# A change to a kernel

A Trainium2 kernel in raw Bass. Each change is traced through the code before it is run; then its result is given, and at the end why.

## The inputs

From the reference program:

~~~python
D_MODEL = 1024
BATCH = 1
SEQ = 256
DEPTH = 1
HEAD_DIM = 64
DSA_HEADS = 16
DSA_KV_DIM = 64
IDX_HEADS = 8
IDX_DIM = 32
DSA_TOPK = 256
NSA_HEADS = 16
NSA_KV_HEADS = 2
NSA_GROUP = NSA_HEADS // NSA_KV_HEADS
CMP_BLOCK = 32
CMP_STRIDE = 16
SEL_BLOCK = 64
SEL_TOPN = 4
WINDOW = 512
SSD_INNER = 2 * D_MODEL
SSD_HEAD_DIM = 64
SSD_HEADS = SSD_INNER // SSD_HEAD_DIM
SSD_GROUPS = 4
SSD_HPG = SSD_HEADS // SSD_GROUPS
SSD_STATE = 128
SSD_CONV_DIM = SSD_INNER + 2 * SSD_GROUPS * SSD_STATE
CONV_WIDTH = 4
SSD_CHUNK = 128
D_FF = 4 * D_MODEL
Q_BLOCK = 128
EPS = 1e-6
NEG = -1e30
IN_SPLITS = (DSA_HEADS * HEAD_DIM, DSA_KV_DIM, DSA_KV_DIM, IDX_HEADS * IDX_DIM, IDX_DIM, IDX_HEADS,
             NSA_HEADS * HEAD_DIM, 6 * NSA_KV_HEADS * HEAD_DIM, 3 * NSA_HEADS,
             SSD_INNER, SSD_CONV_DIM, SSD_HEADS, 3 * D_MODEL)
D_IN = sum(IN_SPLITS)
DEPTH_2 = 2
EPS_RMS = 1e-6
EPS_LN = 1e-5
W_CONV = D_MODEL
CONV_K = 31
W_POOL = D_MODEL
POOL_WINDOWS = (2, 4, 8, 16)
def setup_inputs(seed=0):
    out = dict(first_inputs(seed))
    for name, value in second_inputs(seed + 1).items():
        if name != "x":
            out[name + "_2"] = value
    return out
def setup_inputs(seed=0):
    import zlib
    import numpy as np
    out = dict(_drawn_inputs(seed))
    spreads = {}
    factors = {'dsa_q_norm': 8.0,
     'dsa_k_norm': 8.0,
     'nsa_q_norm': 8.0,
     'nsa_k_norm': 8.0,
     'nsa_cmp_pos': 8.0,
     'ssd_conv_b': 3.809,
     'ssd_d': 6.833,
     'ssd_norm_g': 5.202,
     'norm2_g': 3.207,
     'norm_even_2': 7.798,
     'conv_a_b_2': 61.642,
     'ln_a_g_2': 64.0,
     'ln_a_b_2': 64.0,
     'pool_b_2': 31.372,
     'pool_scale_2': 2.826,
     'norm_odd_2': 39.04,
     'conv_c_b_2': 36.08,
     'b_rg_2': 195.674,
     'b_ig_2': 64.0,
     'final_norm_2': 23.088}
    for name, (base, spread) in spreads.items():
        noise = np.random.default_rng([zlib.crc32(name.encode()), seed]).standard_normal(out[name].shape)
        drawn = base * np.exp(spread * noise) if base else spread * noise
        out[name] = jnp.asarray(drawn.astype(out[name].dtype))
    for name, factor in factors.items():
        out[name] = (out[name] * factor).astype(out[name].dtype)
    return out
~~~

## The kernel

This version passes the check below. Parts that the changes do not touch are left out, as marked.

~~~python
from contextlib import ExitStack
import concourse.bass as bass
from concourse import mybir
F32 = mybir.dt.float32
F32R = mybir.dt.float32r
ALU = mybir.AluOpType
ACT = mybir.ActivationFunctionType
AX = mybir.AxisListType
P = 128
S = 256
NT = S // P
D = 1024
KD = D // P
HD = 64
NEG = -1e30
MARK = -3e38
TOPK = 64
SCALE = HD ** -0.5
N_CMP = 15
SSD_H = 32
FFC = 4 * D // P
LRU_H = 12
CONV_K = 31
WINDOWS = (2, 4, 8, 16)
RING = 5
HIS = 3
AHEAD = 2
TOK = 408
TOK_IW, TOK_NG, TOK_DT, TOK_DV, TOK_VS, TOK_VW = 0, 8, 56, 88, 152, 280
COLUMNS = [("norm1", 8), ("dq_g", 1), ("dk_g", 1), ("nq_g", 1), ("nk_g", 3), ("cmp_pos", 64),
# ... lines 31 to 34 left out
AT, _n = {}, 0
for _name, _w in COLUMNS:
    AT[_name] = _n
    _n += _w
NCOLS = _n
PHASES = [("iq", 2, 8), ("ik", 1, 8), ("dk", 1, 8), ("kc", 1, 8), ("vc", 1, 8), ("ks", 1, 8), ("kw", 1, 8),
          ("dq", 8, 8), ("nq", 8, 8), ("xbc", 24, 8), ("sz", 16, 8), ("mg", 24, 8),
          ("br_dsa", 8, 8), ("br_nsa", 8, 8), ("br_ssd", 8, 16), ("w_out", 8, 8),
          ("ff1", 32, 8), ("ff2", 8, 32), ("val_glu", 16, 8), ("b_val", 8, 8), ("b_gate", 8, 8),
          ("a_gate", 8, 8), ("pool", 8, 2), ("even_yb", 8, 8), ("even_ya", 8, 8), ("xr", 12, 8), ("gate", 12, 8),
          ("odd_out", 8, 12)]
ON_VECTOR = {"br_dsa", "br_nsa", "br_ssd", "w_out", "ff1", "ff2", "even_yb", "even_ya", "xr", "odd_out"}
TWICE = {"xbc", "sz", "a_gate", "b_gate", "gate"}
LATE_TAG = {"iq": "h0u", "ik": "h0u", "dk": "h0u", "kc": "h0u", "vc": "h0u", "ks": "h0u", "kw": "h0u", "val_glu": "h2u"}
HEAD = [("job", "iq", 0), ("job", "iq", 1), ("job", "ik", 0), ("job", "dk", 0), ("job", "kc", 0), ("job", "vc", 0),
        ("job", "ks", 0), ("job", "kw", 0)]
LATE = HEAD + [("job", "val_glu", j) for j in range(6)]
GAIN = {"h0u": "norm1", "y": "ssd_g", "h1": "norm2", "h2u": "even_g", "h3u": "odd_g"}
ADDED_BY = {"h1": "w_out", "h2u": "ff2", "h3u": "even_ya"}
HF_ROUND = {0: 0, 2: 1, 3: 2, 4: 3}
PLAIN = {"b_val", "pool"}
XT, HH, HL, DQ, NQ, SZ, XB, MGA, MGB, XD = 0, 8, 16, 24, 32, 40, 56, 80, 88, 96
KCP, DK, KC, VC, KS, KW = 40, 44, 45, 46, 47, 48
WTOK, HF0 = 56, 69
WCMP = 80
RL, IDX = 96, 100
IQ, IKZ = 112, 114
XW, HST = 112, 116
HF = 116
FFH, FFL, FFR, FFS = 24, 56, 88, 92
UB, VA, TA, AC, GA, GB, BV, DP, YA, YB, YAL, YBL, SQ = 24, 33, 41, 49, 57, 65, 73, 82, 90, 98, 106, 33, 114
XC, U2, WG, H3L, GG, LA, W1, H3H, LYH, LYL = 24, 36, 48, 84, 60, 72, 96, 108, 36, 72
ARENA = 124
def schedule():
    out = []
    jobs = {name: [("job", name, i) for i in range(n)] for name, n, _ in PHASES}
    def squared(q, projections, tag=None):
        for c, job in enumerate(projections):
            if tag and c >= 1:
                out.append(("lo", tag, c - 1))
            out.extend([job, ("nsq", q, c)])
            if tag:
                out.append(("split", tag, c))
            if c >= 1:
                out.append(("nsum", q, c - 1))
        if tag:
            out.append(("lo", tag, 7))
# ... lines 82 to 88 left out
    for n, job in enumerate(HEAD):
# ... lines 90 to 106 left out
    for n, job in enumerate(jobs["dq"] + jobs["nq"]):
# ... lines 108 to 150 left out
    for n, job in enumerate(wide):
# ... lines 152 to 178 left out
        if j >= 2:
            out.append(("split", "ff", j - 2))
    squared(2, jobs["ff2"], "h2u")
    out.append(("pads",))
    pool, a_gate, even_yb = jobs["pool"], jobs["a_gate"], jobs["even_yb"]
    val_glu, b_val = jobs["val_glu"], jobs["b_val"]
    first = val_glu[0:6]
    for i in range(8):
        first += [b_val[i]] + val_glu[6 + 10 * i // 8:6 + 10 * (i + 1) // 8]
    normed = {0: (0, 1, 2), 1: (3, 4, 5), 2: (6, 7)}
    LATE_EVEN, done = val_glu[0:6], -1
    conv = 0
    for n, job in enumerate(first + a_gate + jobs["b_gate"] + pool):
        out.append(job)
        if job == val_glu[0]:
            out += [("nsum", 2, 7), ("norm", 2)]
        if len(LATE_EVEN) > done:
            if done >= 0:
                out += [("scale", LATE_EVEN[done])] + [("hf", 2, c) for c in normed.get(done, ())]
                out += [("split", "h2", c) for c in normed.get(done, ())]
            done += 1
            if done == 5:
                out.append(("scale", LATE_EVEN[5]))
                done += 1
        if n >= 5 and conv < 32:
            out.append(("econv", conv))
            conv += 1
            if conv in (10, 18, 26):
                out += [("lnm", conv // 8 * 2 - 2), ("lnm", conv // 8 * 2 - 1)]
        if job[1] == "b_val":
            out.append(("winsum", job[2]))
        elif job[1] == "pool" and job[2] >= 2:
            out.append(("split", "yb", job[2] - 2))
    out += [("split", "yb", 6), ("split", "yb", 7)]
    assert conv == 32
    out += [("lnm", 6), ("lnm", 7), ("ln",)] + [("lsq", c) for c in range(8)]
    out += even_yb[0:2] + [("lnv",)] + even_yb[2:4]
# ... lines 216 to 235 left out
    gate = jobs["gate"]
# ... lines 237 to 259 left out
    order = [s for s in out if s[0] == "job"]
# ... lines 261 to 270 left out
    out = final
    assert len(set(out)) == len(out)
    return out
def psum_tenants(steps):
    turns = {"proj": [], "score": [], "turn": [], "pv": [], "mean": []}
    where = {}
    def add(group, key, readers):
        where[key] = (group, len(turns[group]))
        turns[group].append(readers)
    for s in steps:
        k = s[0]
        if k == "job":
            add("proj", s, "D" if s[1] in ON_VECTOR else "AD" if s[1] in TWICE else "A")
        elif k in ("tok", "cmp_mm", "idx", "st"):
            add("score", s, "A")
        elif k in ("sA", "pA", "cbt"):
            add("score", s, "D")
        elif k == "rgi":
            add("score", s, "AD")
        elif k == "qm":
            if s[1] == 0:
                add("mean", ("qroot",), "A")
        elif k == "uA":
            add("score", s, "A")
        elif k in ("vcmp", "pT", "sB", "btr"):
# ... lines 296 to 302 left out
        elif k in ("norm", "acum", "ynorm"):
# ... lines 304 to 311 left out
def program(nc, x_t, w_stream, w_tok, w_cmp, w_rgi, cols, rows, out):
# ... lines 313 to 315 left out
    blocks, first = {}, {}
    at = 0
    order = [s for s in steps if s[0] == "job"]
    for s in order:
        n = next(k for name, _, k in PHASES if name == s[1])
        first[s], blocks[s] = at, n
# ... lines 322 to 332 left out
    with ExitStack() as ctx:
        def sb(name, shape):
            return ctx.enter_context(nc.sbuf_tensor(name, shape, F32))
        def psum(name, shape):
            return ctx.enter_context(nc.psum_tensor(name, shape, F32))
        sems = {}
        def sem(name):
            if name not in sems:
                sems[name] = ctx.enter_context(nc.semaphore(name))
            return sems[name]
        def under(name, shape, back):
            return nc.alloc_sbuf_tensor_at(name, shape, F32R, offset=nc.sbuf_base - back)
# ... lines 345 to 348 left out
        ring_hi = ctx.enter_context(nc.sbuf_tensor("ring_hi", [P, HIS, 8, P], F32R))
# ... lines 350 to 388 left out
        half = sb("half", [P, 172])
# ... lines 390 to 393 left out
        bank = {"proj": [psum(f"p_proj{i}", [P, 512]) for i in range(3)],
                "score": [psum(f"p_score{i}", [P, 512]) for i in range(2)],
                "turn": [psum("p_turn", [P, 512])]}
# ... lines 397 to 403 left out
        read = {(g, e): sem(f"{g}_read_{'act' if e == 'A' else 'dve'}") for g in turns for e in "AD"}
        w_in = [sem(f"w_in{i}") for i in range(RING)]
        def A(c, n=1):
            return arena[:, c, :] if n == 1 else arena[:, c:c + n, :]
        def R(c):
            return arena_r[c // 4][:, c % 4, :]
        def flat(c, n):
            return arena[:, c:c + n, :].rearrange("p c s -> p (c s)")
# ... lines 412 to 415 left out
        xd = [flat(XD + 8 * t, 8) for t in range(NT)]
        xw, hst = flat(XW, 4), flat(HST, 8)
        ub = flat(UB, 9)[:, 0:8 * (S + 30)].rearrange("p (c s) -> p c s", c=8)
        wrgi = flat(WG, 12).rearrange("p (h m n) -> p h m n", h=12, m=2)
        bv = flat(BV, 9)[:, 0:8 * (S + 16)].rearrange("p (c s) -> p c s", c=8)
        def col(name, i=0):
            return par[:, AT[name] + i:AT[name] + i + 1]
        def gate_of(j):
            if j < 16:
                return A((MGA if j < 8 else MGB) + j % 8)
            return [kk_w[:, 0, 0, :], kk_w[:, 0, 1, :], kk_w[:, 1, 0, :], kk_w[:, 1, 1, :],
                    caus[:, 0, :], caus[:, 1, :], sqb[:, 1, :], root[:, 1, :]][j - 16]
        def lru_sum(h):
            at = (bank["turn"] + bank["pv"] + bank["score"])[h // 2 % 4]
            return at[:, S * (h % 2):S * (h % 2) + S]
        def slot(key):
            g, n = where[key]
            return bank[g][n % slots[g]][:, 0:256 if g == "mean" else 512]
        def turn(key):
            return where[key][1]
        def readers_done(eng, key):
            g, n = where[key]
            prev = n - slots[g]
            if prev >= 0:
                for e in turns[g][prev]:
                    eng.wait_ge(read[g, e], sum(e in r for r in turns[g][:prev + 1]))
        def was_read(eng, key, reader="A"):
            g, n = where[key]
            eng.wait_ge(read[g, reader], sum(reader in r for r in turns[g][:n + 1]))
# ... lines 445 to 459 left out
        def source_count(tag, c):
            return c + 1 + (8 * HF_ROUND[int(tag[1])] if tag[0] == "h" else 0)
# ... lines 462 to 469 left out
        def on_gpsimd(u):
            if unit_of[u] in ("br_dsa", "dq", "nq", "val_glu", "b_gate", "a_gate", "even_yb", "xr", "gate"):
                return True
            if unit_of[u] in ("xbc",):
                return hi_turn[u] % 3 > 0
            return hi_turn[u] % 2 == 0
# ... lines 476 to 479 left out
        def remainder(eng, u):
            eng.wait_ge(sem("w_hi_ready"), hi_turn[u])
            return eng.tensor_tensor(ring_lo[:, u % RING, :, :].rearrange("p k n -> p (k n)"),
                                     ring[:, u % RING, :, :].rearrange("p k n -> p (k n)"),
                                     ring_hi[:, hi_slot[u], :, :].rearrange("p k n -> p (k n)").bitcast(F32),
                                     ALU.subtract)
        def part_remainder(eng, tag, c):
            src, hi, lo, _, _ = parts[tag]
            eng.wait_ge(sem(f"hi_{tag}"), c + 1)
            return eng.tensor_tensor(lo(c), src(c), hi(c).bitcast(F32), ALU.subtract)
        qn = [(A(DK), S, 52), (A(KS), S, 54), (A(KW), S, 55),
              (kcr[:, 0, :, :].rearrange("p g n -> p (g n)"), 64, 53)]
        def soft(i):
            if i < 16:
                return i // 8, i % 8, kk_d[:, :, :], DQ, dmask, TOK_DV, None
            u, kind = (i - 16) // 2, (i - 16) % 2
            t, c = u // 8, u % 8
            g = c // 4
            kk = (kk_w if kind else kk_s)[:, g, :, :]
            return t, c, kk, NQ, caus, (TOK_VW if kind else TOK_VS) + 64 * g, kind + 1
        CONSTS, ZEROS, IKZ_ZEROS = 5 + 4 * 16, 21, 17
        SMALL_ZEROS = 14
        block = ctx.enter_context(nc.Block())
        @block.sync
        def _(sp_eng):
# ... lines 505 to 507 left out
            for u in range(n_units):
# ... lines 509 to 511 left out
                if u >= RING:
                    sp_eng.wait_ge(filled["proj"], used[u - RING])
                if u == first["job", "even_ya", 5] // 8:
                    sp_eng.wait_ge(sem("yaf_ready"), 8)
                    sp_eng.dma_start(flat(WG, 12), w_rgi).then_inc(sem("wrgi_in"), 16)
                sp_eng.dma_start(ring[:, u % RING, :, :].rearrange("p k n -> p (k n)"),
                                 w_stream[u]).then_inc(w_in[u % RING], 16)
            for c in range(0, 8, 2):
                sp_eng.wait_ge(sem("hf_ready"), 8 * HF_ROUND[4] + c + 2)
                sp_eng.dma_start(out[:, c:c + 2, :], arena[:, HF + c:HF + c + 2, :]).then_inc(sem("stored"), 16)
            sp_eng.wait_ge(sem("stored"), 64)
        @block.gpsimd
# ... lines 524 to 526 left out
            def note(semaphore):
                n = str(semaphore.name)
                counts[n] = counts.get(n, 0) + 1
                last[:] = [semaphore, counts[n]]
            def settle():
                if last:
                    pool.wait_ge(*last)
                    last.clear()
            def link(ins):
                ins.then_inc(sem("pool_chain"), 1)
                note(sem("pool_chain"))
                settle()
            n = [0]
            def const(ins):
                ins.then_inc(consts, 1)
                note(consts)
                n[0] += 1
# ... lines 544 to 603 left out
                    remainder(pool, s[1]).then_inc(sem("w_lo_pool"), 1); note(sem("w_lo_pool"))
# ... lines 605 to 609 left out
                    pool.memset(ub[:, :, 0:30], 0.0).then_inc(sem("pads_ready"), 1); note(sem("pads_ready"))
                    pool.memset(bv[:, :, 0:16], 0.0).then_inc(sem("pads_ready"), 1); note(sem("pads_ready"))
# ... lines 612 to 616 left out
                        pool.wait_ge(sem("pads_ready"), 2)
# ... lines 618 to 629 left out
        def _(act):
            act.dma_start(row[:, :], rows).then_inc(sem("row_in"), 16)
            counts, last = {}, []
            def note(semaphore):
                n = str(semaphore.name)
                counts[n] = counts.get(n, 0) + 1
                last[:] = [semaphore, counts[n]]
            def settle():
                if last:
                    act.wait_ge(*last)
                    last.clear()
            def link(ins):
                ins.then_inc(sem("act_chain"), 1)
                note(sem("act_chain"))
                settle()
            def take(key):
                act.wait_ge(filled[where[key][0]], turn(key) + 1)
                return slot(key)
# ... lines 648 to 650 left out
            for s in steps:
# ... lines 652 to 675 left out
                elif k == "cmp_mm":
# ... lines 677 to 682 left out
                    act.activation(kcr[0:64, 1, :, 0:N_CMP], v_cmp, ACT.Copy)\
                        .then_inc(read["score", "A"], 1); note(read["score", "A"])
                elif k == "qsq":
                    i = s[1]
                    ps = take(s)
                    act.activation(root[:, i % 2, 0:qn[i][1]], ps[:, 0:qn[i][1]], ACT.Sqrt, bias=small[:, 0:1])\
                        .then_inc(read["pv", "A"], 1); note(read["pv", "A"])
                elif k == "idx":
                    i = s[1]
# ... lines 692 to 695 left out
                    act.activation(arena[:, RL + 2 * (i % 2):RL + 2 * (i % 2) + 2, 0:kl], ps, ACT.Relu)\
                        .then_inc(read["score", "A"], 1); note(read["score", "A"])
                elif k == "vcmp":
                    ps = take(s)
                    for b in range(2):
                        for g in range(2):
                            for h in range(2):
                                r = 32 * (2 * b + h)
                                ins = act.activation(vcl[r:r + N_CMP, 2 * b + g, 64 * h:64 * h + 64],
                                                     ps[32 * g:32 * g + N_CMP, 0:64], ACT.Copy)
                    ins.then_inc(read["turn", "A"], 1); note(read["turn", "A"])
                elif k == "qroot":
                    ps = take(s)
# ... lines 709 to 715 left out
                elif k == "pT":
                    act.activation(pct[:, s[1], :], take(s), ACT.Copy).then_inc(read["turn", "A"], 1)
                elif k == "sE":
                    i = s[1]
# ... lines 720 to 727 left out
                elif k == "sB":
# ... lines 729 to 733 left out
                    act.activation(sbuf_t[:, i % 2, 0:256 * (t + 1)], ps[:, 0:256 * (t + 1)], ACT.Copy)\
                        .then_inc(read["turn", "A"], 1); note(read["turn", "A"])
                elif k == "sC" and s in where:
                    i = s[1]
                    t, c, _, q, _, _, _ = soft(i)
                    act.wait_ge(sem("pv_done"), i + 1)
                    act.activation(A(q + c)[:, P * t:P * t + P], slot(s)[:, 0:P], ACT.Copy)\
                        .then_inc(read["pv", "A"], 1); note(read["pv", "A"])
                elif k == "xsilu":
                    j = s[1]
                    was_read(act, ("job", "xbc", j), "D")
                    if j >= 1:
                        act.wait_ge(sem("silu_done"), j)
                    act.activation(xth, A(XB + j), ACT.Tanh).then_inc(sem("xtanh"), 1); note(sem("xtanh"))
                elif k == "btr":
                    ps = take(s)
                    act.activation(bmt[:, :, :].rearrange("p g n -> p (g n)"), ps, ACT.Copy)\
                        .then_inc(read["turn", "A"], 1); note(read["turn", "A"])
                elif k == "st":
                    g = s[1]
                    ps = take(s)
                    act.activation(hst[:, 512 * g:512 * g + 512], ps, ACT.Copy).then_inc(read["score", "A"], 1); note(read["score", "A"])
                elif k == "uE":
                    i = s[1]
# ... lines 758 to 765 left out
                    if t == 1:
                        if i >= 10:
                            act.wait_ge(sem("pv_done"), 48 + i - 1)
                        ins = act.activation(sbuf_t[:, i % 2, :], ps, ACT.Exp)
                    ins.then_inc(read["score", "A"], 1); note(read["score", "A"])
                    settle()
                    act.activation(l, l, ACT.Exp, scale=-1.0).then_inc(sem("l_ready"), 1); note(sem("l_ready"))
                elif k == "wsplit":
                    u = s[1]
                    act.wait_ge(w_in[u % RING], 16 * (u // RING + 1))
                    if hi_before[u] is not None:
                        act.wait_ge(filled["proj"], used[hi_before[u]])
                    act.activation(ring_hi[:, hi_slot[u], :, :].rearrange("p k n -> p (k n)"),
                                   ring[:, u % RING, :, :].rearrange("p k n -> p (k n)"), ACT.Copy)\
# ... lines 780 to 802 left out
                elif k == "ynorm":
                    ps = take(s)
                    act.activation(root[:, 0, :], ps, ACT.Sqrt, bias=small[:, 3:4], scale=0.5).then_inc(read["mean", "A"], 1); note(read["mean", "A"])
                elif k == "lsq":
                    c = s[1]
                    act.wait_ge(sem("lsub"), c + 1)
                    act.activation(A(SQ + c), A(AC + c), ACT.Square).then_inc(sem("lsq_ready"), 1); note(sem("lsq_ready"))
                elif k == "lnv":
                    ps = take(s)
                    act.activation(root[:, 0, :], ps, ACT.Sqrt, bias=small[:, 1:2]).then_inc(read["mean", "A"], 1); note(read["mean", "A"])
                elif k == "lnout":
                    c = s[1]
                    act.wait_ge(sem("ln_z"), c + 1)
                    link(act.activation(A(AC + c), A(AC + c), ACT.Identity, bias=half[:, 8 + c:9 + c],
                                        scale=half[:, c:c + 1]))
                    act.activation(A(SQ + c), A(AC + c), ACT.Tanh).then_inc(sem("ln_tanh"), 1); note(sem("ln_tanh"))
                elif k == "uroot":
                    h = s[1]
                    act.wait_ge(sem("u_ready"), h + 1)
                    act.activation(A(U2 + h), A(U2 + h), ACT.Sqrt).then_inc(sem("usqrt"), 1); note(sem("usqrt"))
                elif k == "ysq":
                    c = s[1]
                    was_read(act, ("uB", 8 + c // 2), "D")
                    if c == 0:
                        act.wait_ge(read["proj", "D"], gate_reads[15])
                    if c >= 3:
                        act.wait_ge(sem("ysum_done"), c - 2)
                    act.activation(th[:, c % 3, :], A(XB + c), ACT.Square).then_inc(sem("ysq_ready"), 1); note(sem("ysq_ready"))
# ... lines 831 to 836 left out
                elif k == "rgi":
# ... lines 838 to 844 left out
                    act.activation(A(U2 + h), rg, ACT.Tanh, bias=half[:, 40 + h:41 + h],
                                   scale=half[:, 40 + h:41 + h]).then_inc(sem("u_ready"), 1); note(sem("u_ready"))
                    act.activation(A(LA + h), rg, ACT.Exp, bias=half[:, 160 + h:161 + h],
                                   scale=half[:, 160 + h:161 + h]).then_inc(read["score", "A"], 1); note(read["score", "A"])
                elif k == "job" and s[1] not in ON_VECTOR:
                    _, name, j = s
                    if s in LATE:
                        act.wait_ge(sem("scaled"), LATE.index(s) + 1)
                    else:
                        act.wait_ge(filled["proj"], filled_at[s])
                    ps = slot(s)[:, 0:S]
                    done = read["proj", "A"]
                    if name == "pool":
                        act.activation(A(HF + j), ps, ACT.Identity, bias=half[:, 56 + j:57 + j],
                                       scale=col("pool_s", j)).then_inc(done, 1); note(done)
                    elif name == "iq":
                        act.activation(A(IQ + j), ps, ACT.Copy).then_inc(done, 1); note(done)
                    elif name == "ik":
                        act.wait_ge(sem("zeros"), IKZ_ZEROS)
                        for a in range(4):
                            ins = act.activation(ikz[32 * a:32 * a + 32, a, :], ps[32 * a:32 * a + 32, :], ACT.Copy)
                        ins.then_inc(done, 1); note(done)
                    elif name in ("dk", "kc", "vc", "ks", "kw"):
                        to = {"dk": DK, "kc": KC, "vc": VC, "ks": KS, "kw": KW}[name]
                        act.activation(A(to), ps, ACT.Copy).then_inc(done, 1); note(done)
                    elif name in ("dq", "nq"):
                        n = j if name == "dq" else 8 + j
                        act.activation(A((DQ if name == "dq" else NQ) + j), ps, ACT.Copy)
                        if n >= 2:
                            act.wait_ge(sem("qm_done"), n - 1)
                        act.activation(sqb[:, n % 2, :], ps, ACT.Square).then_inc(done, 1); note(done)
                    elif name == "xbc":
                        act.activation(A(XB + j), ps, ACT.Identity, scale=half[:, 64 + 4 * j + 3:65 + 4 * j + 3],
                                       bias=col("ssd_cb", j)).then_inc(done, 1); note(done)
                    elif name == "mg":
                        if j >= 16:
                            was_read(act, ("sA", 47), "D")
                        act.activation(gate_of(j), ps, ACT.Tanh, scale=0.5).then_inc(done, 1); note(done)
                    elif name == "val_glu":
                        c = j // 2
                        if j % 2 == 0:
                            act.activation(A(VA + c), ps, ACT.Copy, scale=0.5).then_inc(done, 1); note(done)
                        else:
                            act.activation(A(TA + c), ps, ACT.Tanh, scale=0.5).then_inc(done, 1); note(done)
                    elif name == "b_val":
                        if j == 0:
                            act.wait_ge(sem("pads_ready"), 2)
                        act.activation(A(DP + j), ps, ACT.Copy)
                        act.activation(bv[:, j, 16:16 + S], ps, ACT.Copy, scale=1.0 / WINDOWS[j // 2]).then_inc(done, 1); note(done)
                    elif name in ("sz", "a_gate", "b_gate", "gate"):
                        b = ths[0]
                        ths[0] += 1
                        if b >= 3:
                            act.wait_ge(read["proj", "D"], gate_reads[b - 3])
                        act.activation(th[:, b % 3, :], ps, ACT.Tanh, scale=0.5).then_inc(done, 1); note(done)
        @block.vector
        def _(dve):
            counts, last = {}, []
            def note(semaphore):
                n = str(semaphore.name)
                counts[n] = counts.get(n, 0) + 1
                last[:] = [semaphore, counts[n]]
            def settle():
                if last:
                    dve.wait_ge(*last)
                    last.clear()
            def link(ins):
                ins.then_inc(sem("dve_chain"), 1)
                note(sem("dve_chain"))
                settle()
            def pair(ins):
                ins.then_inc(sem("dve_chain"), 1)
                note(sem("dve_chain"))
                dve.wait_ge(sem("dve_chain"), counts[str(sem("dve_chain").name)] - 1)
            def take(key):
                dve.wait_ge(filled[where[key][0]], turn(key) + 1)
                return slot(key)
            zeros = [0]
            def fill(ap, value):
                dve.memset(ap, value).then_inc(sem("zeros"), 1)
                note(sem("zeros"))
                zeros[0] += 1
# ... lines 927 to 944 left out
            for s in steps:
# ... lines 946 to 989 left out
                elif k == "scale":
                    job = s[1]
                    dve.wait_ge(filled["proj"], filled_at[job])
                    ps = slot(job)[:, 0:S]
                    dve.tensor_tensor(ps, ps, rinv[:, :], ALU.mult).then_inc(sem("scaled"), 1); note(sem("scaled"))
                elif k == "ffr":
                    j = s[1]
                    job = ("job", "ff1", j)
                    dve.wait_ge(filled["proj"], filled_at[job])
                    if j >= 4:
                        dve.wait_ge(sem("ffs_ready"), j - 3)
                    dve.scalar_tensor_tensor(out=A(FFR + j % 4), in0=slot(job)[:, 0:S], scalar=0.0, in1=rinv[:, :],
                                             op0=ALU.max, op1=ALU.mult)\
                        .then_inc(read["proj", "D"], 1); note(read["proj", "D"])
                elif k == "mgr":
                    j = s[1]
# ... lines 1006 to 1130 left out
                elif k == "pA":
# ... lines 1132 to 1137 left out
                    dve.tensor_tensor(e, ps, r.unsqueeze(2).to_broadcast([P, 16, N_CMP]), ALU.mult)\
                        .then_inc(read["score", "D"], 1); note(read["score", "D"])
                    settle()
                    link(dve.tensor_tensor(e, e, cneg[:, t, 0:N_CMP].unsqueeze(1).to_broadcast([P, 16, N_CMP]),
# ... lines 1142 to 1145 left out
                elif k == "pB":
# ... lines 1147 to 1155 left out
                    if t == 1:
                        dve.wait_ge(filled["turn"], turn(("pT", 0)) + 1)
                    dve.tensor_tensor(pc[:, :, 0:N_CMP], e, crow[:, 2, :].unsqueeze(2).to_broadcast([P, 16, N_CMP]),
                                      ALU.mult).then_inc(sem("pc_ready"), 1); note(sem("pc_ready"))
                elif k == "sA":
# ... lines 1161 to 1165 left out
                    if i >= 4:
                        dve.wait_ge(filled["turn"], turn(("sB", i - 4)) + 1)
                    for h in range(2):
                        n = 32 * t + (0 if gate is None else 16) + 2 * c + h
                        ins = dve.tensor_tensor_reduce(out=x[:, h, :], in0=ps[:, h, :], in1=mask[:, t, 0:kl],
                                                       scale=nrq[:, n:n + 1], scalar=-MARK, op0=ALU.add, op1=ALU.min,
                                                       accum_out=srow[:, i % 4, 2 + h:3 + h])
                    ins.then_inc(read["score", "D"], 1); note(read["score", "D"])
                elif k == "sR":
                    i = s[1]
# ... lines 1176 to 1183 left out
                elif k in ("xconv", "oconv"):
# ... lines 1185 to 1190 left out
                    else:
                        dve.wait_ge(filled["proj"], filled_at[job])
                        link(dve.tensor_tensor(ps[:, 0:S], ps[:, 0:S], rinv[:, :], ALU.mult))
                        link(dve.tensor_scalar(dst, ps[:, 0:S], col("odd_cw", 4 * j + 3), col("odd_cb", j),
                                               ALU.mult, ALU.add))
                    for tap in range(3):
# ... lines 1197 to 1200 left out
                        if tap < 2:
                            link(ins)
                    ins.then_inc(read["proj", "D"], 1); note(read["proj", "D"])
                elif k == "xsilu":
                    j = s[1]
# ... lines 1206 to 1208 left out
                elif k == "xtr":
# ... lines 1210 to 1212 left out
                    dve.tensor_tensor(
                        xd[t][:, 512 * q:512 * q + 512].rearrange("p (h e) -> p h e", h=8),
                        ps[:, :].rearrange("p (h e) -> p h e", h=8),
                        sp[:, 5, 32 * t + 8 * q:32 * t + 8 * q + 8].unsqueeze(2).to_broadcast([P, 8, 64]),
                        ALU.mult).then_inc(read["turn", "D"], 1); note(read["turn", "D"])
                elif k == "cbt":
                    ps = take(s).rearrange("p (g i) -> p g i", g=4)
                    dve.tensor_tensor(cbt[:, s[1], :].rearrange("p (g i) -> p g i", g=4), ps,
                                      upper[:, :].unsqueeze(1).to_broadcast([P, 4, P]), ALU.mult)\
                        .then_inc(read["score", "D"], 1); note(read["score", "D"])
                elif k == "uB":
                    i = s[1]
# ... lines 1225 to 1227 left out
                    if i == 0:
                        dve.wait_ge(read["proj", "D"], gate_reads[15])
                    for cc in range(2):
                        c = 2 * hq + cc
                        xs = A(XB + c)[:, P * t:P * t + P]
                        ins = dve.scalar_tensor_tensor(out=ps[:, P * cc:P * cc + P], in0=xs, scalar=col("ssd_d", c),
                                                       in1=ps[:, P * cc:P * cc + P], op0=ALU.mult, op1=ALU.add)
                    link(ins)
                    for cc in range(2):
                        c = 2 * hq + cc
                        ins = dve.tensor_tensor(A(XB + c)[:, P * t:P * t + P], ps[:, P * cc:P * cc + P],
                                                A(SZ + c)[:, P * t:P * t + P], ALU.mult)
                    ins.then_inc(read["pv", "D"], 1); note(read["pv", "D"])
                elif k == "ynorm":
                    was_read(dve, s)
                    link(dve.reciprocal(rin, root[:, 0, :]))
                elif k == "econv":
                    c, eighth = s[1] // 8 * 2, s[1] % 8
                    sums = (bank["score"] + bank["turn"] + bank["pv"])[c // 2]
                    if s[1] == 0:
                        was_read(dve, ("uA", 15))
                    if eighth == 0:
                        was_read(dve, ("job", "val_glu", 2 * c + 3))
                        if c == 0:
                            dve.wait_ge(sem("pads_ready"), 2)
                        for cc in (c, c + 1):
                            pair(dve.scalar_tensor_tensor(out=ub[:, cc, 30:30 + S], in0=A(TA + cc), scalar=1.0,
                                                          in1=A(VA + cc), op0=ALU.add, op1=ALU.mult))
                        for cc in (c, c + 1):
                            pair(dve.tensor_scalar(sums[:, S * (cc - c):S * (cc - c) + S], ub[:, cc, 0:S],
                                                   col("even_cw", CONV_K * cc), col("even_cb", cc),
                                                   ALU.mult, ALU.add))
                    for tap in range(4 * eighth + (eighth == 0), min(4 * eighth + 4, CONV_K)):
                        if tap == CONV_K - 1:
                            settle()
                        for cc in (c, c + 1):
                            acc = sums[:, S * (cc - c):S * (cc - c) + S]
                            ins = dve.scalar_tensor_tensor(out=A(AC + cc) if tap == CONV_K - 1 else acc,
                                                           in0=ub[:, cc, tap:tap + S],
                                                           scalar=col("even_cw", CONV_K * cc + tap), in1=acc,
# ... lines 1268 to 1272 left out
                elif k == "ln":
                    ps = take(s)
                    for c in range(8):
                        dve.tensor_tensor(A(AC + c), A(AC + c), ps, ALU.subtract).then_inc(sem("lsub"), 1); note(sem("lsub"))
                    settle()
                    dve.nop().then_inc(read["mean", "D"], 1); note(read["mean", "D"])
                elif k == "lnv":
                    was_read(dve, s)
                    link(dve.reciprocal(rin, root[:, 0, :]))
                    for c in range(8):
                        dve.tensor_tensor(A(AC + c), A(AC + c), rin, ALU.mult).then_inc(sem("ln_z"), 1); note(sem("ln_z"))
                elif k == "lnout":
                    c = s[1]
                    dve.wait_ge(sem("ln_tanh"), c + 1)
                    link(dve.scalar_tensor_tensor(out=A(SQ + c), in0=A(SQ + c), scalar=1.0, in1=A(AC + c),
                                                  op0=ALU.add, op1=ALU.mult))
                    dve.scalar_tensor_tensor(out=A(SQ + c), in0=A(SQ + c), scalar=0.5, in1=A(GA + c),
                                             op0=ALU.mult, op1=ALU.mult)\
                        .then_inc(sem("yaf_ready"), 1); note(sem("yaf_ready"))
                elif k == "lw":
                    h = s[1]
                    was_read(dve, ("rgi", h))
                    ig = slot(("rgi", h))[:, S:2 * S]
                    link(dve.scalar_tensor_tensor(out=ig, in0=ig, scalar=1.0, in1=A(XC + h), op0=ALU.add, op1=ALU.mult))
                    dve.scalar_tensor_tensor(out=A(W1 + h), in0=A(LA + h), scalar=1.0, in1=ig,
                                             op0=ALU.add, op1=ALU.mult).then_inc(read["score", "D"], 1); note(read["score", "D"])
                elif k == "scanout":
                    h = s[1]
                    dve.wait_ge(read["proj", "D"], gate_reads[32 + h])
                    dve.scalar_tensor_tensor(out=A(GG + h), in0=lru_sum(h), scalar=0.25, in1=A(GG + h),
                                             op0=ALU.mult, op1=ALU.mult)\
# ... lines 1304 to 1309 left out
                elif k == "job" and s[1] in ("sz", "a_gate", "b_gate") or k == "gact":
                    if k == "gact":
                        s = s[1]
                    to = {"sz": SZ, "a_gate": GA, "b_gate": GB, "gate": GG}[s[1]] + s[2]
                    b = ths[0]
                    ths[0] += 1
                    was_read(dve, s)
                    if s[1] == "sz" and s[2] == 0:
                        dve.wait_ge(sem("kk_ready"), 4)
                    dve.scalar_tensor_tensor(out=A(to), in0=th[:, b % 3, :], scalar=1.0, in1=slot(s)[:, 0:S],
                                             op0=ALU.add, op1=ALU.mult).then_inc(read["proj", "D"], 1)
                    note(read["proj", "D"])
                elif k == "job" and s[1] == "pool":
                    j = s[2]
                    was_read(dve, s)
                    dve.scalar_tensor_tensor(out=A(GB + j), in0=A(HF + j), scalar=0.5, in1=A(GB + j),
                                             op0=ALU.mult, op1=ALU.mult)\
                        .then_inc(sem("ybf_ready"), 1); note(sem("ybf_ready"))
                elif k == "job" and s[1] in ON_VECTOR and s[1] not in ("ff1", "xr"):
                    _, name, j = s
                    dve.wait_ge(filled["proj"], filled_at[s])
                    ps = slot(s)[:, 0:S]
                    done = read["proj", "D"]
                    mine = sum("D" in r for r in turns["proj"][:turn(s) + 1])
                    if name == "br_dsa":
                        dve.wait_ge(sem("mg_ready"), j + 1)
                        dve.tensor_tensor(A(MGA + j), ps, A(MGA + j), ALU.mult).then_inc(done, 1); note(done)
                    elif name in ("br_nsa", "br_ssd"):
                        dve.wait_ge(sem("mg_ready"), (9 if name == "br_nsa" else 17) + j)
                        dve.tensor_tensor(sqb[:, 0, :], ps, gate_of((8 if name == "br_nsa" else 16) + j), ALU.mult).then_inc(done, 1); note(done)
                        dve.wait_ge(done, mine)
                        ins = dve.tensor_tensor(A(MGA + j), A(MGA + j), sqb[:, 0, :], ALU.add)
                        if name == "br_nsa":
# ... lines 1343 to 1345 left out
                    else:
                        dve.tensor_tensor(A(XT + j), A(XT + j), ps, ALU.add).then_inc(done, 1); note(done)
                        dve.wait_ge(done, mine)
        @block.tensor
        def _(pe):
            pe.wait_ge(sem("zeros"), SMALL_ZEROS)
            seen = set()
            for s in steps:
# ... lines 1354 to 1367 left out
                elif k == "tok":
# ... lines 1369 to 1372 left out
                    for c in range(8):
                        pe.wait_ge(sem("hf_ready"), c + 1)
                        mm = pe.matmul(slot(s)[:, 0:TOK], A(HF0 + c)[:, P * t:P * t + P], wtok[:, c, :],
                                       start=(c == 0), stop=(c == 7))
                    mm.then_inc(filled["score"], 1)
                elif k == "acum":
                    readers_done(pe, s)
# ... lines 1380 to 1385 left out
                elif k == "cmp_mm":
# ... lines 1387 to 1389 left out
                    for v in range(2):
                        for m in range(16):
                            mm = pe.matmul(slot(s)[0:64, 256 * v:256 * v + 2 * N_CMP], wcmp[:, v, m, :],
                                           kcp[:, v, m, :, :].rearrange("p g n -> p (g n)"),
                                           start=(m == 0), stop=(m == 15))
                    mm.then_inc(filled["score"], 1)
                elif k == "qsq":
                    i = s[1]
# ... lines 1398 to 1400 left out
                    pe.matmul(slot(s)[:, 0:w], mean_h[:, :], th[:, i % 2, 0:w], start=True, stop=True)\
                        .then_inc(filled["pv"], 1)
                elif k == "idx":
                    i = s[1]
# ... lines 1405 to 1409 left out
                    pe.matmul(ps, A(IQ + m)[:, P * t:P * t + P], ikz[:, 2 * pair:2 * pair + 2, 0:kl],
                              start=True, stop=True).then_inc(filled["score"], 1)
                elif k == "vcmp":
                    readers_done(pe, s)
                    was_read(pe, ("cmp_mm",))
                    pe.transpose(slot(s)[0:64, 0:64], kcr[0:64, 1, :, :].rearrange("p g n -> p (g n)"),
                                 ident[0:64, 0:64]).then_inc(filled["turn"], 1)
                elif k == "qm":
                    n = s[1]
# ... lines 1419 to 1426 left out
                elif k == "pA":
# ... lines 1428 to 1430 left out
                    for c in range(8):
                        mm = pe.matmul(slot(s)[:, 64 * c:64 * c + 64], A(NQ + c)[:, P * t:P * t + P],
                                       kk_c[:, c // 4, :, :].rearrange("p h n -> p (h n)"), start=True, stop=True)
                    mm.then_inc(filled["score"], 1)
                elif k == "pT":
                    t = s[1]
                    readers_done(pe, s)
                    pe.wait_ge(sem("pc_ready"), t + 1)
                    for m in range(4):
                        mm = pe.transpose(slot(s)[:, P * m:P * m + P],
                                          pc[:, 4 * m:4 * m + 4, :].rearrange("p h n -> p (h n)"), ident[:, :])
                    mm.then_inc(filled["turn"], 1)
                elif k == "sA":
                    i = s[1]
# ... lines 1445 to 1452 left out
                    pe.matmul(ps, A(q + c)[:, P * t:P * t + P], kk[:, :, 0:kl], start=True, stop=True)\
                        .then_inc(filled["score"], 1)
                elif k == "sB":
                    i = s[1]
# ... lines 1457 to 1459 left out
                    for kt in range(t + 1):
                        for h in range(2):
                            n = 2 * kt + h
                            mm = pe.transpose(slot(s)[:, P * n:P * n + P],
                                              sbuf_s[:, i % 4, 256 * h + P * kt:256 * h + P * kt + P], ident[:, :])
                    mm.then_inc(filled["turn"], 1)
                elif k == "sC":
                    i = s[1]
# ... lines 1468 to 1603 left out
                                pe.wait_ge(sem("w_lo_pool" if on_gpsimd(u) else "w_lo_dve"), lo_turn[u])
# ... lines 1605 to 1611 left out
def kernel(**inputs):
# ... lines 1613 to 1618 left out
    (dq, dk, dv, iq, ik, iw, nq, nkv, ng, sz, xbc, dt, mg) = [w[:, cuts[i]:cuts[i + 1]] for i in range(13)]
    kc, vc, ks, vs, kw, vw = [nkv[:, 128 * i:128 * i + 128] for i in range(6)]
    def tiles(m):
        K, N = m.shape
        return m.reshape(K // 128, 128, N // 128, 128).transpose(2, 0, 1, 3)
    even = a["w_in_even_2"][0]
    val, glu, a_gate, b_val, b_gate = [even[:, 1024 * i:1024 * i + 1024] for i in range(5)]
# ... lines 1626 to 1629 left out
        "xbc": tiles(xbc), "sz": tiles(sz), "mg": tiles(mg),
        "br_dsa": tiles(a["w_br_dsa"][0]), "br_nsa": tiles(a["w_br_nsa"][0]), "br_ssd": tiles(a["w_br_ssd"][0]),
        "w_out": tiles(a["w_out"][0]), "ff1": tiles(a["w_ff1"][0]), "ff2": tiles(a["w_ff2"][0]),
        "val_glu": np.stack([tiles(val), tiles(glu)], axis=1).reshape(16, 8, 128, 128),
        "b_val": tiles(b_val), "b_gate": tiles(b_gate), "a_gate": tiles(a_gate),
        "pool": a["pool_w_2"][0].reshape(4, 2, 128, 2, 128).transpose(0, 3, 1, 2, 4).reshape(8, 2, 128, 128),
        "even_ya": tiles(a["w_out_even_2"][0][:D]), "even_yb": tiles(a["w_out_even_2"][0][D:]), "xr": tiles(odd[:, :1536]), "gate": tiles(odd[:, 1536:]),
# ... lines 1637 to 1647 left out
    def chunks(v):
        return v.reshape(-1, 128).T
    def twice(v):
        return np.concatenate([v, v]).reshape(128, 1)
# ... lines 1652 to 1673 left out
    aps = [nc.dram_tensor(k, v.shape, mybir.dt.from_np(v.dtype), kind="ExternalInput").ap() for k, v in arrays.items()]
    out = nc.dram_tensor("out_t", (128, 8, 256), F32, kind="ExternalOutput").ap()
# ... lines 1676 to 1680 left out
~~~

## The check

Each version is built for the chip and then run in the instruction-level simulator with its race detector on. The run must end, and the outputs must be finite and agree with the reference within bounds. A version can fail by a data race, a semaphore race, a deadlock, NaN or inf, wrong values, a read of memory that it has not written, or a refusal by the build. The simulator fills memory that was never written with NaN and refuses most reads of bytes that still belong to an earlier tile. The race detector takes semaphore waits and drains, with what follows from them, as order. Queue order serves between TensorE's matmuls and transposes, except in the row-tile case below; on another engine it does not order a compute instruction's write after an earlier compute instruction's read, whatever the distance. It also counts as data races, when nothing orders them, two engines on one PSUM bank and 32-partition quadrant, reads included; two matmuls from different row tiles of one tiling mode into one bank and quadrant; and two Pool instructions in which different Q7 cores both read or both write the same 16 partitions, the cores being counted from each operand's start partition. A wait on an engine's compute instruction covers its earlier compute instructions. Most reads of SBUF or PSUM bytes last written under another tensor's name are refused, padding included.

## Change 1, to the kernel above

~~~diff
--- before.py
+++ after.py
@@ -44,13 +44,13 @@
           ("a_gate", 8, 8), ("pool", 8, 2), ("even_yb", 8, 8), ("even_ya", 8, 8), ("xr", 12, 8), ("gate", 12, 8),
           ("odd_out", 8, 12)]
 ON_VECTOR = {"br_dsa", "br_nsa", "br_ssd", "w_out", "ff1", "ff2", "even_yb", "even_ya", "xr", "odd_out"}
-TWICE = {"xbc", "sz", "a_gate", "b_gate", "gate"}
+TWICE = {"xbc", "sz", "a_gate", "b_gate", "gate", "pool"}
 LATE_TAG = {"iq": "h0u", "ik": "h0u", "dk": "h0u", "kc": "h0u", "vc": "h0u", "ks": "h0u", "kw": "h0u", "val_glu": "h2u"}
 HEAD = [("job", "iq", 0), ("job", "iq", 1), ("job", "ik", 0), ("job", "dk", 0), ("job", "kc", 0), ("job", "vc", 0),
         ("job", "ks", 0), ("job", "kw", 0)]
 LATE = HEAD + [("job", "val_glu", j) for j in range(6)]
 GAIN = {"h0u": "norm1", "y": "ssd_g", "h1": "norm2", "h2u": "even_g", "h3u": "odd_g"}
-ADDED_BY = {"h1": "w_out", "h2u": "ff2", "h3u": "even_ya"}
+ADDED_BY = {"h1": "w_out", "h2u": "ff2", "h3u": "even_ya", "yb": "pool"}
 HF_ROUND = {0: 0, 2: 1, 3: 2, 4: 3}
 PLAIN = {"b_val", "pool"}
 XT, HH, HL, DQ, NQ, SZ, XB, MGA, MGB, XD = 0, 8, 16, 24, 32, 40, 56, 80, 88, 96
@@ -188,7 +188,10 @@
     normed = {0: (0, 1, 2), 1: (3, 4, 5), 2: (6, 7)}
     LATE_EVEN, done = val_glu[0:6], -1
     conv = 0
-    for n, job in enumerate(first + a_gate + jobs["b_gate"] + pool):
+    order = first + a_gate + jobs["b_gate"] + pool
+    for n, job in enumerate(order):
+        if n >= 8 and order[n - 1][1] == "val_glu" and order[n - 1][2] % 2:
+            out.append(("ubm", order[n - 1][2] // 2))
         out.append(job)
         if job == val_glu[0]:
             out += [("nsum", 2, 7), ("norm", 2)]
@@ -200,6 +203,8 @@
             if done == 5:
                 out.append(("scale", LATE_EVEN[5]))
                 done += 1
+        if n == 3 or n == 5 or n == 7:
+            out.append(("ubm", n // 2 - 1))
         if n >= 5 and conv < 32:
             out.append(("econv", conv))
             conv += 1
@@ -280,7 +285,7 @@
     for s in steps:
         k = s[0]
         if k == "job":
-            add("proj", s, "D" if s[1] in ON_VECTOR else "AD" if s[1] in TWICE else "A")
+            add("proj", s, "D" if s[1] in ON_VECTOR else "AD" if s[1] in TWICE or s[1] == "val_glu" and s[2] % 2 else "A")
         elif k in ("tok", "cmp_mm", "idx", "st"):
             add("score", s, "A")
         elif k in ("sA", "pA", "cbt"):
@@ -425,6 +430,8 @@
                 return A((MGA if j < 8 else MGB) + j % 8)
             return [kk_w[:, 0, 0, :], kk_w[:, 0, 1, :], kk_w[:, 1, 0, :], kk_w[:, 1, 1, :],
                     caus[:, 0, :], caus[:, 1, :], sqb[:, 1, :], root[:, 1, :]][j - 16]
+        def ln_gate(c):
+            return (bank["score"] + bank["turn"] + bank["pv"])[c % 4][:, 0:S]
         def lru_sum(h):
             at = (bank["turn"] + bank["pv"] + bank["score"])[h // 2 % 4]
             return at[:, S * (h % 2):S * (h % 2) + S]
@@ -815,7 +822,9 @@
                     act.wait_ge(sem("ln_z"), c + 1)
                     link(act.activation(A(AC + c), A(AC + c), ACT.Identity, bias=half[:, 8 + c:9 + c],
                                         scale=half[:, c:c + 1]))
-                    act.activation(A(SQ + c), A(AC + c), ACT.Tanh).then_inc(sem("ln_tanh"), 1); note(sem("ln_tanh"))
+                    if c >= 4:
+                        act.wait_ge(sem("yaf_ready"), c - 3)
+                    act.activation(ln_gate(c), A(AC + c), ACT.Tanh).then_inc(sem("ln_tanh"), 1); note(sem("ln_tanh"))
                 elif k == "uroot":
                     h = s[1]
                     act.wait_ge(sem("u_ready"), h + 1)
@@ -855,7 +864,7 @@
                     ps = slot(s)[:, 0:S]
                     done = read["proj", "A"]
                     if name == "pool":
-                        act.activation(A(HF + j), ps, ACT.Identity, bias=half[:, 56 + j:57 + j],
+                        act.activation(ps, ps, ACT.Identity, bias=half[:, 56 + j:57 + j],
                                        scale=col("pool_s", j)).then_inc(done, 1); note(done)
                     elif name == "iq":
                         act.activation(A(IQ + j), ps, ACT.Copy).then_inc(done, 1); note(done)
@@ -885,7 +894,7 @@
                         if j % 2 == 0:
                             act.activation(A(VA + c), ps, ACT.Copy, scale=0.5).then_inc(done, 1); note(done)
                         else:
-                            act.activation(A(TA + c), ps, ACT.Tanh, scale=0.5).then_inc(done, 1); note(done)
+                            act.activation(ps, ps, ACT.Tanh, scale=0.5).then_inc(done, 1); note(done)
                     elif name == "b_val":
                         if j == 0:
                             act.wait_ge(sem("pads_ready"), 2)
@@ -1241,18 +1250,20 @@
                 elif k == "ynorm":
                     was_read(dve, s)
                     link(dve.reciprocal(rin, root[:, 0, :]))
+                elif k == "ubm":
+                    c = s[1]
+                    job = ("job", "val_glu", 2 * c + 1)
+                    was_read(dve, job)
+                    if c == 0:
+                        dve.wait_ge(sem("pads_ready"), 2)
+                    dve.scalar_tensor_tensor(out=ub[:, c, 30:30 + S], in0=slot(job)[:, 0:S], scalar=1.0, in1=A(VA + c),
+                                             op0=ALU.add, op1=ALU.mult).then_inc(read["proj", "D"], 1); note(read["proj", "D"])
                 elif k == "econv":
                     c, eighth = s[1] // 8 * 2, s[1] % 8
                     sums = (bank["score"] + bank["turn"] + bank["pv"])[c // 2]
                     if s[1] == 0:
                         was_read(dve, ("uA", 15))
                     if eighth == 0:
-                        was_read(dve, ("job", "val_glu", 2 * c + 3))
-                        if c == 0:
-                            dve.wait_ge(sem("pads_ready"), 2)
-                        for cc in (c, c + 1):
-                            pair(dve.scalar_tensor_tensor(out=ub[:, cc, 30:30 + S], in0=A(TA + cc), scalar=1.0,
-                                                          in1=A(VA + cc), op0=ALU.add, op1=ALU.mult))
                         for cc in (c, c + 1):
                             pair(dve.tensor_scalar(sums[:, S * (cc - c):S * (cc - c) + S], ub[:, cc, 0:S],
                                                    col("even_cw", CONV_K * cc), col("even_cb", cc),
@@ -1284,9 +1295,9 @@
                 elif k == "lnout":
                     c = s[1]
                     dve.wait_ge(sem("ln_tanh"), c + 1)
-                    link(dve.scalar_tensor_tensor(out=A(SQ + c), in0=A(SQ + c), scalar=1.0, in1=A(AC + c),
+                    link(dve.scalar_tensor_tensor(out=ln_gate(c), in0=ln_gate(c), scalar=1.0, in1=A(AC + c),
                                                   op0=ALU.add, op1=ALU.mult))
-                    dve.scalar_tensor_tensor(out=A(SQ + c), in0=A(SQ + c), scalar=0.5, in1=A(GA + c),
+                    dve.scalar_tensor_tensor(out=A(SQ + c), in0=ln_gate(c), scalar=0.5, in1=A(GA + c),
                                              op0=ALU.mult, op1=ALU.mult)\
                         .then_inc(sem("yaf_ready"), 1); note(sem("yaf_ready"))
                 elif k == "lw":
@@ -1322,9 +1333,9 @@
                 elif k == "job" and s[1] == "pool":
                     j = s[2]
                     was_read(dve, s)
-                    dve.scalar_tensor_tensor(out=A(GB + j), in0=A(HF + j), scalar=0.5, in1=A(GB + j),
+                    dve.scalar_tensor_tensor(out=A(GB + j), in0=slot(s)[:, 0:S], scalar=0.5, in1=A(GB + j),
                                              op0=ALU.mult, op1=ALU.mult)\
-                        .then_inc(sem("ybf_ready"), 1); note(sem("ybf_ready"))
+                        .then_inc(read["proj", "D"], 1); note(read["proj", "D"])
                 elif k == "job" and s[1] in ON_VECTOR and s[1] not in ("ff1", "xr"):
                     _, name, j = s
                     dve.wait_ge(filled["proj"], filled_at[s])
~~~

### Trace

1. The diff in order.
 - `TWICE` gains "pool": pool tenants of group proj become "AD".
 - `ADDED_BY` gains "yb": "pool".
 - `schedule()`: the local `order` and the new steps `("ubm", c)`.
 - `psum_tenants`: odd val_glu jobs become "AD".
 - `ln_gate(c)`: columns 0:256 of score0, score1, turn, pv0 by `c % 4`.
 - ACT lnout: tanh goes to `ln_gate(c)`, with a wait on yaf_ready for c >= 4.
 - ACT pool and odd val_glu: in place in their proj bank.
 - DVE ubm: writes `ub[:, c, 30:286]` and increments proj_read_dve. econv loses its two ub products and their waits.
 - DVE lnout: goes through `ln_gate(c)`, result still in SQ + c.
 - DVE pool: reads its slot and increments proj_read_dve in place of ybf_ready.

2. Does each c get exactly one ubm? The slices `6 + 10 * i // 8` give 6, 7, 8, 9, 11, 12, 13, 14, 16. So `order` is: n 0..5 = vg0..5, 6 b0, 7 vg6, 8 b1, 9 vg7, 10 b2, 11 vg8, 12 b3, 13 vg9, 14 vg10, 15 b4, 16 vg11, 17 b5, 18 vg12, 19 b6, 20 vg13, 21 b7, 22 vg14, 23 vg15, 24 a_gate0. `n // 2 - 1` at n = 3, 5, 7 gives ubm 0, 1, 2. The head-of-loop test gives ubm 3 at n=10, 4 at 14, 5 at 17, 6 at 21, 7 at 24. All eight appear once, so the uniqueness assert holds. `order` is rebound later by `order = [s for s in out if s[0] == "job"]`, so the reused name is harmless.

3. Is each ub chunk produced before its econv? econv(0) at n=5 comes after ubm(1) in the same trip. econv(8) at n=13 needs c=2, 3 (n=7, 10). econv(16) at n=21 needs 4, 5 (14, 17). econv(24) at n=29 needs 6, 7 (21, 24). The program order is right.

4. Can the new D readers deadlock the three proj slots? Job n reuses the slot of n-3. Job 4 needs ubm(0), queued at n=3 behind only scale vg2. ubm(0) needs ACT on vg1, which needs `scaled` for vg1; that scale is emitted at n=2. Job 6 needs ubm(1) at n=5, and its vg3 was scaled at n=4; the scales of vg4 and vg5 in front of it need jobs 4 and 5, neither of which needs ubm(1). Job 8 needs ubm(2) at n=7, vg5 scaled at n=5. Job 12 needs ubm(3), in front of job 10. Job 26 needs ubm(7), in front of job 24. No cycle.

5. Do the counts on proj_read_dve still match the turns? `was_read` and `readers_done` sum "D" over turns, so increments must come in turn order. ubm 0..7 come in order of c; b_val and even val_glu have no D; ubm(7) precedes a_gate0. Pool increments follow b_gate and precede even_yb. The order matches. `gate_reads` is built in lines left out. `gate_reads[32 + h]` needs the 32 sz, a_gate and b_gate entries before gate; whether that list is filtered by `TWICE` cannot be seen.

6. Does ubm read finished data? `was_read(dve, job)` waits for ACT's read count of the odd job, after its in-place Tanh. VA + c came from the even job, earlier on ACT, and a wait on an engine's compute instruction covers its earlier compute instructions. Operands are one PSUM and one SBUF input, within the Trainium skill's PSUM page rule of at most one PSUM tensor input for VectorE.

7. Is the DVE write in ubm ordered before the DVE read in econv? The old `pair` calls supplied this. The Trainium skill's VectorE page says the DRAIN after every DVE op does not make a same-engine read-after-write safe.
 - c=0: scale vg4 waits for PE's vg4, which waits for ubm(0)'s increment. Covered.
 - c=2..7: several econv `pair` waits lie between, on instructions issued after the ubm. Example: ubm(3) at n=10, econv(5), (6) and (7) before econv(8). Covered.
 - c=1: ubm(1) is the step just before econv(0). The first `pair(dve.tensor_scalar(...))` on cc=0 waits for its count less one, which leaves ubm(1) uncovered; the second reads `ub[:, 1, 0:S]`. ubm ends with `note(read["proj", "D"])`, so a `settle()` at the head of each DVE step would close it. The head is in lines left out (946 onward). The general use of `note` as a step's last act, with `settle()` waiting for what it noted last, fits such a head, but no printed line shows it. This remains open.

8. Are the ln_gate banks free? ACT's first tanh into score0 follows `wait_ge(sem("ln_z"), c + 1)`; DVE issued all econv work on those banks earlier. At c=4 ACT waits yaf_ready 1, the increment of c=0's second DVE op, the last reader of score0; at c=7 it waits 4. DVE meanwhile works on another bank: ACT cannot write bank c % 4 until DVE has left it. DVE's lnout c-4 comes before ACT's need in step order, so there is no cycle. DVE touches `ln_gate(c)` only after ln_tanh c+1.

9. Does a later PE tenant meet ln_gate? rgi writes the score banks, and its weights are loaded by SP only after `wait_ge(sem("yaf_ready"), 8)`, past every lnout. The PE's wait on wrgi_in is not printed, but it must exist for the operand. PE's lnm, ln and lnv tenants use the mean group. lru_sum on turn and pv is later DVE work.

10. SQ + c is now written by DVE alone in lnout. PE read the squares for lnv; DVE's `was_read(dve, s)` in lnv follows ACT's read, which follows that fill. The write after read is ordered. The second op follows `link`, so it sees the finished product in PSUM. The value is still 0.5·(tanh+1)·z·GA.

11. Pool: ACT writes its bank in fp32, DVE waits `was_read(dve, s)`, then multiplies by GB. The slot's next PE writer waits for both readers. Nothing printed still waits on ybf_ready. The split of yb must wait on the pool D count through `ADDED_BY`; its wait builder is left out. For w_out, ff2 and even_ya the same event, the read increment on the writing DVE op, marks the chunk ready, so the entry is consistent with pool's new increment.

12. Arithmetic: ubm computes (tanh + 1) · (0.5·val), as before; pool and lnout are unchanged apart from location. TA is no longer written, and no printed reader of it remains.

13. No printed line gives a certain failure. The riskiest access is econv(0)'s read of `ub[:, 1, 0:S]` straight after ubm(1), closed only by a step-head `settle()` that is not printed; if absent, it would be a data race. Next come the unprinted gate_reads filter and the yb wait. The slot cycle and the count order close on printed lines. The forecast is a pass, with a data race as the main alternative.

Verdict before the run: it passes the check (chance of passing: 67 in 100).

### Result

The version passed the check. It also gave the right result on a Trainium2 chip.

## Why change 1 passed

A near version failed with a data race:

~~~text
PsumBankConflict: PSUM bank conflict (core 0): PE WRITE(p_proj0) and the earlier DVE READ(p_proj0) both use PSUM bank 0, partitions 0-31, and nothing orders them: the earlier instruction is DVE instruction #1109 and engine PE is only synchronized with DVE instructions through #1108.
[cut]
~~~

From that version to this one:

~~~diff
--- before.py
+++ after.py
@@ -191,4 +191,6 @@
     order = first + a_gate + jobs["b_gate"] + pool
     for n, job in enumerate(order):
+        if n >= 8 and order[n - 1][1] == "val_glu" and order[n - 1][2] % 2:
+            out.append(("ubm", order[n - 1][2] // 2))
         out.append(job)
         if job == val_glu[0]:
@@ -204,6 +206,4 @@
         if n == 3 or n == 5 or n == 7:
             out.append(("ubm", n // 2 - 1))
-        elif n >= 8 and order[n - 1][1] == "val_glu" and order[n - 1][2] % 2:
-            out.append(("ubm", order[n - 1][2] // 2))
         if n >= 5 and conv < 32:
             out.append(("econv", conv))
~~~

The easiest place to break is the order in which DVE increments the proj read count. `readers_done` waits for `sum(e in r for r in turns[g][:prev + 1])`, a total that names no tenant, so DVE must finish its proj readers in turn order. `out.append(("ubm", order[n - 1][2] // 2))` now stands before `out.append(job)`. At n=24, `ubm` 7 (val_glu 15) therefore comes ahead of a_gate 0, whose turn is later.

The near version appended the same `ubm` after the job. DVE handled a_gate 0 first, and its increment supplied the count that PE takes to mean val_glu 15 was read. PE's next tenant of that bank could then start before `ubm` 7 had read it. The message fits: PE writes `p_proj0`, is synchronized with DVE through #1108, and the reader is #1109. The message names no steps. By elimination the early count is a_gate 0's, the late reader is `ubm` 7, and the writer is a_gate 2, the third job after val_glu 15. The other four moved `ubm` steps stand beside b_val or an even val_glu, which have no D reader, so their order in the count does not change.

The deciding rule comes from the code: a summed count proves a read only if increments follow the turns. That two engines on one bank and quadrant collide is stated by the message and by the Trainium skill's PSUM page.

The trace in hindsight. The forecast was right. Step 5 decided it: it requires increments in turn order and notes "ubm(7) precedes a_gate0", exactly what the near version breaks. Step 13 still ranked other risks first.

Step 4 is false in "behind only scale vg2": at n=3 `done` is 2, so the `hf` and `split` steps of chunks 6 and 7 also stand before `ubm` 0. They add no proj reader, and the pass shows no deadlock. Step 9 is incomplete where it puts `lru_sum` on turn and pv: its list ends with `bank["score"]`, so it uses the score banks too, still after every `lnout`.

Rested on left-out lines, among others: step 5 (`gate_reads`), step 7 (the step-head `settle()` and the tap waits), step 9 (the wait on `wrgi_in`) and step 11 (the yb wait). The pass settles in the simulator that `ub` chunk 1, the gate counts and the yb split are ordered and right, though not by which lines.

To carry over. When a new reader joins a semaphore whose waits are totals over tenants in turn order, check that its engine issues it before the reader of every later tenant, above all where it sits next to a job that has a reader on the same engine.
